# A change to a kernel

A Trainium2 kernel in raw Bass. Each change is traced through the code before it is run; then its result is given, and at the end why.

## The inputs

From the reference program:

~~~python
D_MODEL = 1024
BATCH = 1
SEQ = 256
DEPTH = 2
MIX_WIDTH = D_MODEL
HALF_W = MIX_WIDTH // 2
HEAD_DIM = 64
A_HEADS = HALF_W // (2 * HEAD_DIM)
A_QK_W = A_HEADS * 2 * HEAD_DIM
A_V_W = A_HEADS * 2 * HEAD_DIM
B_HEADS = HALF_W // HEAD_DIM
B_W = B_HEADS * HEAD_DIM
IDX_HEADS = 8
IDX_DIM = 32
DSA_TOPK = 256
C_HEADS = HALF_W // HEAD_DIM
C_W = C_HEADS * HEAD_DIM
MOBA_BLOCK = 256
MOBA_TOPK = 3
S5_GROUP_CH = 16
S5_GROUPS = HALF_W // S5_GROUP_CH
S5_STATE = 64
S5_W = S5_GROUPS * S5_GROUP_CH
ROPE_THETA = 500000.0
ROT_HEAD = HEAD_DIM // 4
ROT_IDX = IDX_DIM // 4
Q_BLOCK = 128
MOBA_QBLOCK = 64
N_GROUPS = 4
EXPERTS_PER_GROUP = 8
N_EXPERTS = N_GROUPS * EXPERTS_PER_GROUP
TOPK_FINE = 2
EXPERT_FF = 512
MOE_BLOCK = 128
NORM_EPS = 1e-6
N_EVEN = (DEPTH + 1) // 2
N_ODD = DEPTH // 2
EVEN_SPLIT = (A_QK_W, A_QK_W, A_V_W, B_W, B_W, B_W, IDX_HEADS * IDX_DIM, IDX_DIM, IDX_HEADS)
EVEN_IN = sum(EVEN_SPLIT)
ODD_SPLIT = (C_W, C_W, C_W, S5_W)
ODD_IN = sum(ODD_SPLIT)
~~~

The reference program's inputs, by name, type and shape:

~~~text
x: float32 [1, 256, 1024]
c: float32 [1, 1024]
ada_w: float32 [2, 1024, 6144]
ada_b: float32 [2, 6144]
moe_wg: float32 [2, 1024, 4]
moe_bg: float32 [2, 4]
moe_we: float32 [2, 1024, 32]
moe_be: float32 [2, 32]
moe_w1: float32 [2, 32, 1024, 512]
moe_w3: float32 [2, 32, 1024, 512]
moe_w2: float32 [2, 32, 512, 1024]
ev_w_in: float32 [1, 1024, 3368]
ev_w_out: float32 [1, 1024, 1024]
a_qn: float32 [1, 64]
a_kn: float32 [1, 64]
a_lq1: float32 [1, 64]
a_lk1: float32 [1, 64]
a_lq2: float32 [1, 64]
a_lk2: float32 [1, 64]
a_subln: float32 [1, 128]
b_qn: float32 [1, 64]
b_kn: float32 [1, 64]
b_idx_kn: float32 [1, 32]
od_w_in: float32 [1, 1024, 2048]
od_w_out: float32 [1, 1024, 1024]
c_qn: float32 [1, 64]
c_kn: float32 [1, 64]
s5_lam_re: float32 [1, 32, 64]
s5_lam_im: float32 [1, 32, 64]
s5_b_re: float32 [1, 32, 64, 16]
s5_b_im: float32 [1, 32, 64, 16]
s5_c_re: float32 [1, 32, 16, 64]
s5_c_im: float32 [1, 32, 16, 64]
s5_d: float32 [1, 32, 16]
s5_log_dt: float32 [1, 32]
s5_glu_w: float32 [1, 512, 512]
s5_glu_b: float32 [1, 512]
~~~

## The kernel

This version passes the check below. Parts that the changes do not touch are left out, as marked.

~~~python
from contextlib import ExitStack
import concourse.bass as bass
from concourse import mybir
F32 = mybir.dt.float32
I32 = mybir.dt.int32
ALU = mybir.AluOpType
ACT = mybir.ActivationFunctionType
AX = mybir.AxisListType.X
P = 128
D = 1024
KD = D // P
TOK = 256
TT = TOK // P
LAYERS = 2
NE, NG, EPG = 32, 4, 8
# ... lines 16 to 20 left out
HD = 64
# ... lines 22 to 31 left out
RING = 6
SLOT = 4096
IN0_ORDER = [6, 3, 4, 0, 1, 5, 2]
IN1_ORDER = [3, 0, 1, 2]
# ... lines 36 to 42 stand in the diff
N_MIX1 = N_MOE[0] + 3 * 32
N_ALL = N_MOE[1] + 3 * 32
def n_of(l, *what):
    return LOADS0.index(what) if l == 0 else N_MIX1 + LOADS1.index(what)
def stream():
    slot, fill, old, last, count = [], [], [], {}, [0] * RING
    for n in range(N_ALL):
        s = n % RING
        count[s] += 1
        slot.append(s)
        fill.append(count[s])
        old.append(last.get(s))
        last[s] = n
    return slot, fill, old
SLOT_OF, FILL_OF, OLD_OF = stream()
# ... lines 58 to 64 stand in the diff
    order = [(0, 0), (0, 1)]
    for e in range(1, NE):
        order += [(e, 0), (e, 1), (e - 1, 2)]
# ... lines 68 to 70 left out
def const_layout():
    at, n = {}, 0
# ... lines 73 to 75 left out
        at[name] = (n, n + w)
# ... lines 77 to 79 left out
def build(nc, a, cst_d, out_d):
    ctx = ExitStack()
    with ctx:
        def sb(name, shape, dt=F32):
            return ctx.enter_context(nc.sbuf_tensor(name, shape, dt))
        def sem(name):
            return ctx.enter_context(nc.semaphore(name))
        ring = sb("ring", [P, RING, SLOT])
        cst = sb("cst", [P, CONST_W])
        xT = sb("xT", [P, KD, TOK])
        hT = sb("hT", [P, KD, TOK])
        htok = sb("htok", [P, TT, D])
        modrow = sb("modrow", [P, 512])
        brow = sb("brow", [48 * LAYERS, P])
        modb = sb("modb", [P, LAYERS, 48])
        modc = sb("modc", [P, LAYERS, 48])
        crep = sb("crep", [P, KD, 32])
# ... lines 97 to 117 stand in the diff
        wt = sb("wt", [P, TT, PADE])
        cnti = sb("cnti", [P, LAYERS], I32)
        WORK = 14336
        work = sb("work", [P, WORK])
        def C(name):
            lo, hi = CONST_AT[name]
            return cst[:, lo:hi]
        ident, ones, tri = C("ident"), C("ones"), C("tri")
        class Carve:
            def __init__(self, at=0):
                self.at = at
            def __call__(self, *dims):
# ... lines 130 to 134 left out
                assert self.at <= WORK, self.at
# ... lines 136 to 139 left out
                return ap
        prow = work[0:1, 0:PROWS]
        c = Carve(TT * EV_IN)
# ... lines 143 to 153 stand in the diff
        at0 = c.at
        sqs = c(16, HD)
        c.at = at0
# ... lines 157 to 160 left out
        relu_sb = [htok[:, u_, :].rearrange("p (a b) -> p a b", a=4) for u_ in range(2)]
        c.at = TT * EV_IN + 16 * TOK
        PT = c(2, 4, P)
        c = Carve()
        z1 = c(TT, OD_QKV)
        uT = c(4, TOK)
        tmp16_1 = c(2, 16, 16)
# ... lines 168 to 180 stand in the diff
        Sd = c(4, GE * CH)
        Sw = c(4, GE * CH)
        SwT = c(2, 2, TOK)
# ... lines 184 to 188 left out
        ph = c(2, 2, TOK)
# ... lines 190 to 214 left out
        A4 = ctx.enter_context(nc.psum_tensor("A4", [P, 4, 512], F32))
        B4, B5, B6, B7 = (ctx.enter_context(nc.psum_tensor(f"B{i}", [P, 512], F32)) for i in (4, 5, 6, 7))
        TRB = [B6, B7]
        OB = [B4, B5]
        slot_full = [sem(f"slot_full{i}") for i in range(RING)]
        slot_used = sem("slot_used")
        in_cst, in_x, in_c, in_par, in_late = sem("in_cst"), sem("in_x"), sem("in_c"), sem("in_par"), sem("in_late")
        in_brow, par_rows, par_ready = sem("in_brow"), sem("param_rows"), sem("params_ready")
        s_dve, s_act, s_pool = sem("dve_chain"), sem("act_chain"), sem("pool_chain")
        x_tr = sem("x_transposed")
        x_ev = sem("output_rows")
        c_exp, c_silu, c_tr, c_ready = sem("c_exp"), sem("c_silu"), sem("c_transposed"), sem("c_ready")
        ada_done = sem("ada_rows_done")
        sq_ready, ssq_done, var_ready, sd_ready, h_ready = (sem(n) for n in ("sq_ready", "ssq_done", "var_ready", "sd_ready", "h_ready"))
        proj_done, z_ready = sem("proj_done"), sem("z_ready")
        ms_ready, sq_root = sem("ms_ready"), sem("sq_root")
        tr_done, tr_ev = sem("tr_done"), sem("tr_evacuated")
        qk_ready = sem("qk_ready")
        idx_s, idx_relu, idx_acc_s = sem("idx_logits"), sem("idx_relu"), sem("idx_accumulated")
        score, score_read, negmax, expd, attn_ready = (sem(n) for n in ("score", "score_read", "negmax", "exp_done", "attn_ready"))
        pv_done, o_ready = sem("pv_done"), sem("o_ready")
        wout_done, x_upd = sem("wout_done"), sem("x_updated")
        lam_s, lam_e = sem("lam_sums"), sem("lam_exps")
        logit_done, route_d, route_e, mask_ready, rank_done = (sem(n) for n in (
            "logit_done", "route_diff", "route_exp", "mask_ready", "rank_done"))
        class MoeSems:
            def __init__(self, tag):
                def own(name):
                    return sem(name + tag)
# ... lines 244 to 258 left out
        more_full = [[sem(f"more_full{l}_{m}") for m in range(3)] for l in range(LAYERS)]
        ranks_down = [sem(f"ranks_lowered{l}") for l in range(LAYERS)]
        cnt_ready = sem("chunks_counted")
        more_over = sem("more_steps_over")
        out_s = sem("out_written")
        p5_tr, p5_dt, p5_arg, p5_sc, p5_bt, p5_lam = (sem(n) for n in ("s5_lam_T", "s5_dt", "s5_arg", "s5_sincos", "s5_bt_in", "s5_turns"))
# ... lines 265 to 270 stand in the diff
        def slot(n):
            return SLOT_OF[n]
        def fills(n):
            return 16 * FILL_OF[n]
        def used_after(n):
            if n < N_MIX1:
                return n + 1
            return N_MOE[0] + sum(what[0] != "tab" for what in LOADS1[:n - N_MIX1 + 1])
# ... lines 279 to 284 left out
        def slot4(n):
            return ring[:, slot(n), :].rearrange("p (k n) -> p k n", k=4)
        L0_UNITS = [(1, b, t) for t in range(TT) for b in range(4)] + [(0, b, t) for t in range(TT) for b in range(4)]
        L1_UNITS = [(2, b, t) for t in range(TT) for b in range(4)]
        N0, N1 = len(L0_UNITS), len(L1_UNITS)
        LAG_PT, LAG_PV = 3, 4
        ADA1_COLS_AT = 1
# ... lines 292 to 298 stand in the diff
            if j == ADA1_COLS_AT:
                ORDER.append("ada1c0")
        ORDER += ["oB0", "oB1", "oA0", "oA1", "h0_0", "h0_1", "h0_2", "h0_3", "ada1r1", "ada1c1", "ada1r2", "ada1c2",
                  "C0", "C1", "C2", "C3"]
        ORDER += [f"p{N0 + j}" for j in range(N1)] + ["oC0", "oC1", "h1_0", "h1_1", "h1_2", "h1_3"]
        U = {name: u for u, name in enumerate(ORDER)}
# ... lines 305 to 307 left out
        def more_chunks(eng, l, body, before=None, after=None):
# ... lines 309 to 320 left out
        def _(sp):
            def slot_free(n):
# ... lines 323 to 325 left out
                for l in range(LAYERS):
                    if 0 <= old - N_MOE[l] < 3 * NE:
                        e, m = MOE_ORDER[old - N_MOE[l]]
# ... lines 329 to 335 stand in the diff
                slot_free(n)
                sp.dma_start(dst, src).then_inc(slot_full[slot(n)], 16)
            def load_mixer(l):
                w_in, w_out = (a["ev_w_in"], a["ev_w_out"]) if l == 0 else (a["od_w_in"], a["od_w_out"])
                for q, what in enumerate(LOADS0 if l == 0 else LOADS1):
                    n = q + (0, N_MIX1)[l]
                    if what[0] == "ada":
                        r, q4 = divmod(what[2], 4)
                        load(n, slot_rows(n), a["ada_w"][what[1], 256 * q4:256 * q4 + 256, 2048 * r:2048 * r + 2048]
                             .rearrange("(k p) n -> p k n", p=P))
                    elif what[0] == "in":
                        ch = (IN0_ORDER, IN1_ORDER)[l][what[1]]
                        w = min(512, EV_IN - 512 * ch) if l == 0 else 512
# ... lines 349 to 356 stand in the diff
                        load(n, slot4(n), w_out[0, 512 * what[1]:512 * what[1] + 512, :].rearrange("(k p) n -> p k n", p=P))
            def load_moe(l):
# ... lines 359 to 364 left out
                def more_loads(gb, i):
                    for j in range(GE):
                        for m, w in enumerate((w1, w3, w2)):
                            sp.wait_ge(more[l].y, gb * GE + (j + 1))
                            src = w[bass.ds(i * GE + (NE * l + j), 1)].rearrange("e p n -> p (e n)")
                            sp.dma_start(ring[:, slot(m), :], src).then_inc(more_full[l][m], 16)
                def ring_empty(c):
                    sp.wait_ge(main.y, NE * (l + 1) + 1)
                def ring_free(c):
                    sp.wait_ge(more[l].y, c * NE + (NE + 1))
                    sp.sem_inc(more_over, 1)
                more_chunks(sp, l, more_loads, before=ring_empty, after=ring_free)
            sp.dma_start(cst[:, :], cst_d).then_inc(in_cst, 16)
            sp.dma_start(htok[:, :, :], a["x"][0].rearrange("(t p) d -> p t d", p=P)).then_inc(in_x, 16)
# ... lines 379 to 382 left out
        def _(pe):
            def full(n):
                pe.wait_ge(slot_full[slot(n)], fills(n))
            units = [0]
            def pass_bank(name):
                u = units[0]
                assert ORDER[u] == name, (ORDER[u], name)
                units[0] += 1
                if u >= 2:
                    pe.wait_ge(tr_ev, u - 1)
                return TRB[u % 2]
            def tr_unit(name, parts, waits=()):
                for s, v in waits:
                    pe.wait_ge(s, v)
                bank = pass_bank(name)
# ... lines 398 to 400 left out
                ins.then_inc(tr_done, 1)
# ... lines 402 to 414 left out
            def ada_rows(l, r):
                bank = pass_bank(f"ada{l}r{r}")
                ada_part(bank, l, r, range(KD))
                pe.nop().then_inc(tr_done, 1)
# ... lines 419 to 434 left out
            def project0(ch, n, done):
                full(n)
                w = min(512, EV_IN - 512 * ch)
                for t in range(TT):
                    if done + t >= 2:
                        pe.wait_ge(z_ready, done + t - 1)
                    bank = OB[t]
# ... lines 442 to 477 left out
            def att_pv(base, j, s, b, t):
                pe.wait_ge(tr_ev, U[f"p{base + j}"] + 1)
# ... lines 480 to 502 left out
            def out_proj(l, cc):
# ... lines 504 to 507 left out
                for b in range(4):
                    for k in range(4):
                        for f in (2 * b, 2 * b + 1):
                            ins = pe.matmul(A4[:, b, TOK * (f % 2):TOK * (f % 2) + TOK],
                                            slot4(n)[:, k, P * f:P * f + P], hT[:, 4 * cc + k, :],
                                            start=(cc == 1 and k == 0 and f % 2 == 0), stop=(cc == 0 and k == 3),
                                            skip_group_check=True)
# ... lines 515 to 524 left out
            def moe(l):
# ... lines 526 to 597 left out
                pe.wait_ge(tr_ev, U[f"h{l}_3"] + 1)
# ... lines 599 to 644 left out
            pe.transpose(B4[:, 0:KD], ctmp[:, :], ident[0:KD, 0:KD]).then_inc(c_tr, 1)
            for t in range(TT):
                for h in range(2):
                    tr_unit(f"x{2 * t + h}", [htok[:, t, 512 * h + P * b:512 * h + P * b + P] for b in range(4)], [(in_x, 16)])
            for b in range(4):
                sum_squares(0, b)
            tr_unit("bias", [brow[:, :]], [(in_brow, 16)])
            parameter_rows()
# ... lines 653 to 658 stand in the diff
                    pe.wait_ge(idx_relu, 2)
                for half in range(2):
                    w = P * (t + 1)
                    for m in range(4):
                        ins = pe.matmul(A4[:, m, TOK * half:TOK * half + w], idxT[32 * m:32 * m + 32, half, P * t:P * t + P],
# ... lines 664 to 666 left out
            for q, ch in enumerate(IN0_ORDER):
# ... lines 668 to 671 left out
                if q == 2:
                    ada_columns(0, 1)
                    for t in range(TT):
                        tr_unit(f"idx{t}", [z0[:, t, 3072:3200], z0[:, t, 3200:3328], ikrep[:, t, :]], [(qk_ready, t + 1)])
                if q == 3:
                    pe.wait_ge(par_ready, 1)
# ... lines 678 to 688 stand in the diff
                            tr_unit(f"B{2 * t + h}", [z0[:, t, 1536 + 512 * h + P * b:1536 + 512 * h + P * b + P] for b in range(4)],
                                    [(qk_ready, 3 + t)])
                    index_logits(1)
            ada_rows(1, 0)
            for t in range(TT):
                for h in range(2):
                    tr_unit(f"A{2 * t + h}", [z0[:, t, 512 * h + P * b:512 * h + P * b + P] for b in range(4)], [(qk_ready, 5 + t)])
            pe.wait_ge(idx_relu, 4)
            pe.wait_ge(z_ready, 14)
            pe.wait_ge(tr_ev, U["A3"] + 1)
# ... lines 699 to 702 left out
            for s, name in ((1, "oB"), (0, "oA")):
                for t in range(TT):
                    tr_unit(f"{name}{t}", [htok[:, t, 512 * s + P * b:512 * s + P * b + P] for b in range(4)],
                            [(o_ready, 3 - 2 * s + t)])
                pe.wait_ge(tr_ev, U[f"{name}1"] + 1)
                out_proj(0, s)
            moe(0)
            for b in range(4):
                sum_squares(2, b)
# ... lines 712 to 738 stand in the diff
                pe.wait_ge(z_ready, 14 + f)
                for k in range(KD):
                    ins = pe.matmul(B5[:, 0:TOK], slot8(n)[:, k, P * f:P * f + P], hT[:, k, :],
# ... lines 742 to 751 left out
            bank = pass_bank("ada1r1")
# ... lines 753 to 760 left out
            pe.nop().then_inc(tr_done, 1)
# ... lines 762 to 770 left out
            def gate(j):
# ... lines 772 to 785 left out
                pe.wait_ge(tr_ev, U["C3"] + 1)
            pe.wait_ge(tr_ev, U["C1"] + 1)
# ... lines 788 to 792 left out
            pe.wait_ge(tr_ev, U["oC1"] + 1)
            out_proj(1, 0)
            moe(1)
            for h in range(2):
                pe.wait_ge(x_upd, 12 + 2 * (h + 1))
                for t in range(TT):
                    bank = (B4, B5, B6, B7)[2 * h + t]
# ... lines 800 to 803 left out
        def _(dve):
            count = [0]
            def link(ins):
                count[0] += 1
                ins.then_inc(s_dve, 1)
                dve.wait_ge(s_dve, count[0])
            def tt(out, a0, a1, op):
                link(dve.tensor_tensor(out, a0, a1, op))
# ... lines 812 to 815 left out
            def tell(s, n=1):
                dve.nop().then_inc(s, n)
# ... lines 818 to 827 left out
            def add_bias(l, lo, hi, done):
                dve.wait_ge(tr_ev, U[done] + 1)
# ... lines 830 to 852 left out
            def rope(v, t, n, half, cn, sn, tmp):
                cc = C(cn).rearrange("p (t a) -> p t a", t=2)[:, t, :].unsqueeze(1).to_broadcast([P, n, 2 * half])
                ss = C(sn).rearrange("p (t a) -> p t a", t=2)[:, t, :].unsqueeze(1).to_broadcast([P, n, 2 * half])
                ta, tb = tmp[:, 0, 0:n, 0:2 * half], tmp[:, 1, 0:n, 0:2 * half]
# ... lines 857 to 871 left out
            def softmax_unit(base, j, s, b, t, buf, pr):
# ... lines 873 to 877 left out
                src = A4[:, 2 * (u % 2):2 * (u % 2) + 2, 0:w]
# ... lines 879 to 929 left out
            def route(l):
# ... lines 931 to 974 left out
                n_tok, n_more = small[:, 250:251], small[:, 251:252]
                link(dve.tensor_reduce(n_tok, B5[:, 2 * NE:3 * NE], AX, ALU.max))
                ts(n_more, n_tok, CH + 0.5, None, ALU.is_ge)
# ... lines 978 to 983 stand in the diff
                dbase, ebase, mbase = l * NP5 * GROUPS, l * NE, l * TT * GROUPS
                def matrices(sm, col, g, made):
                    io = C("iota").unsqueeze(1).to_broadcast([P, GE, CH])
                    for t in range(TT):
                        r = rankm[:, t, bass.ds(col, GE)].unsqueeze(2).to_broadcast([P, GE, CH])
                        dve.tensor_tensor(Sd[:, g, t, :].rearrange("p (e s) -> p e s", e=GE), io, r, ALU.is_equal).then_inc(sm.mat, 1)
# ... lines 990 to 995 left out
                def copy_dispatched(sm, g, part, before, bank=B4):
                    dve.wait_ge(sm.disp, before + 1)
                    dst = xgT[:, g, 2 * part:2 * part + 2, :] if part < 4 else SwT[:, g, :, :]
                    dve.tensor_copy(dst, bank[:, :].rearrange("p (a b) -> p a b", a=2)).then_inc(sm.disp_ev, 1)
# ... lines 1000 to 1034 left out
                def lower_ranks(c):
                    dve.tensor_scalar(rankm[:, :, :], rankm[:, :, :], float(CH), None, ALU.subtract).then_inc(ranks_down[l], 1)
# ... lines 1037 to 1055 left out
            dve.tensor_copy(crep[:, :, :], B4[:, 0:KD].unsqueeze(2).to_broadcast([P, KD, 32])).then_inc(c_ready, 1)
            dve.wait_ge(tr_ev, U["x3"] + 1)
            for b in range(4):
                square(b)
            dve.wait_ge(tr_ev, U["bias"] + 1)
            up = modb[:, :, :].rearrange("p l (w c) -> p (l w) c", w=2)[:, :, 8:16]
# ... lines 1062 to 1074 stand in the diff
                ik = z0[:, t, 3328:3360]
                tt(sqs[:, 0, 0:32], ik, ik, ALU.mult)
                ms = small[:, 0:1]
                link(dve.tensor_reduce(ms, sqs[:, 0, 0:32], AX, ALU.add))
# ... lines 1079 to 1082 left out
                rope(ik.unsqueeze(1), t, 1, 4, "ic", "is", tmp16)
                link(dve.tensor_copy(ikrep[:, t, :].rearrange("p (r d) -> p r d", r=4), ik.unsqueeze(1).to_broadcast([P, 4, 32])))
                tell(qk_ready)
            dve.wait_ge(lam_e, 1)
            tt(lamt[:, 4:5], lamt[:, 2:3], lamt[:, 3:4], ALU.subtract)
# ... lines 1088 to 1094 stand in the diff
            tt(q(TH), q(LIM), q(DT), ALU.mult)
            tt(q(ARG), q(LRE), q(DT), ALU.mult)
            ts(q(K), q(TH), 1.0 / TWO_PI, None, ALU.mult)
            ts(q(K), q(K), MAGIC, None, ALU.add)
            ts(q(K), q(K), -MAGIC, None, ALU.add)
            stt(q(TURN), q(K), -C1, q(TH), ALU.mult, ALU.add)
            stt(q(TURN), q(K), -C2, q(TURN), ALU.mult, ALU.add)
            ts(q(TURN), q(TURN), 1.0 / TWO_PI, None, ALU.mult)
            ts(q(TC), q(TURN), 0.25, None, ALU.add)
            for x in (TURN, TC):
                y = T1
                ts(q(T1), q(x), MAGIC, None, ALU.add)
                ts(q(T1), q(T1), -MAGIC, None, ALU.add)
                tt(q(x), q(x), q(T1), ALU.subtract)
            tell(p5_arg)
# ... lines 1110 to 1115 stand in the diff
            tt(q(DEN), q(T1), q(T2), ALU.add)
            link(dve.reciprocal(q(DEN), q(DEN)))
            tt(q(T1), q(ABR), q(LRE), ALU.mult)
            tt(q(T2), q(ABI), q(LIM), ALU.mult)
            tt(q(CRE), q(T1), q(T2), ALU.add)
            tt(q(CRE), q(CRE), q(DEN), ALU.mult)
            tt(q(T1), q(ABI), q(LRE), ALU.mult)
            tt(q(T2), q(ABR), q(LIM), ALU.mult)
            tt(q(CIM), q(T1), q(T2), ALU.subtract)
            tt(q(CIM), q(CIM), q(DEN), ALU.mult)
            cre = q(CRE).unsqueeze(2).to_broadcast([P, 16, 16])
            cim = q(CIM).unsqueeze(2).to_broadcast([P, 16, 16])
            tt(Bbar[:, 0], s5b[:, 0], cre, ALU.mult)
            tt(Btmp, s5b[:, 1], cim, ALU.mult)
            tt(Bbar[:, 0], Bbar[:, 0], Btmp, ALU.subtract)
# ... lines 1131 to 1140 stand in the diff
            def set_norm(s, zr, col):
                for t in range(TT):
                    dve.wait_ge(z_ready, zr - 1 + t)
                    norm_rope(z0[:, t, col:col + SETW].rearrange("p (h d) -> p h d", h=16), t, s, sqs, tmp16)
            set_norm(1, 6, 1536)
            for t in range(TT):
                w = P * (t + 1)
                acc = selb[:, t, 0:w]
                for u in range(2 * t, 2 * t + 2):
                    dve.wait_ge(idx_relu, u + 1)
                    for m in range(4):
                        h = 4 * (u % 2) + m
                        prev = C("cb2")[:, 2 * P - w:2 * P] if h == 0 else acc
                        stt(acc, relu_sb[u % 2][:, m, 0:w], z0[:, t, 3360 + h:3361 + h], prev, ALU.mult, ALU.add)
                    tell(idx_acc_s)
                m8 = small[:, 240:248]
                for _ in range(TOPK // 8):
                    link(dve.max(m8, acc))
                    link(dve.match_replace(acc, m8, acc, SENT))
# ... lines 1160 to 1167 stand in the diff
                    softmax_unit(0, j, *units[j], sc_sb, prob)
                if j - 1 >= 8:
                    combine_unit(j - 1, *units[j - 1][1:])
                if j in (3 + LAG_PV, 7 + LAG_PV):
                    out_rows(0, (j - 3 - LAG_PV) // 4, 1, j - LAG_PV + 1, 512)
            out_rows_a(0, 12)
            out_rows_a(1, 16)
            residual(0, 0)
# ... lines 1176 to 1216 stand in the diff
                    s5_rows(q4 - 1)
            def c_norm(t):
# ... lines 1219 to 1222 left out
            dve.wait_ge(y5_read, 4)
# ... lines 1224 to 1226 left out
            dve.tensor_tensor(w0, w0, y5, ALU.mult).then_inc(tanh_in, 1)
# ... lines 1228 to 1230 left out
            dve.tensor_tensor(gy, w0, y5, ALU.mult).then_inc(gy_ready, 1)
# ... lines 1232 to 1235 left out
            dve.tensor_tensor(hT[:, 4:8, :], gy, vv[:, 1], ALU.mult).then_inc(yo_ready, 1)
# ... lines 1237 to 1241 left out
            for h in range(2):
                for t in range(TT):
                    dve.wait_ge(x_tr, 2 * h + t + 1)
                    dve.tensor_copy(htok[:, t, 512 * h:512 * h + 512], (B4, B5, B6, B7)[2 * h + t][:, :]).then_inc(x_ev, 1)
        @block.scalar
        def _(act):
            count = [0]
            def link(ins):
                count[0] += 1
                ins.then_inc(s_act, 1)
                act.wait_ge(s_act, count[0])
# ... lines 1253 to 1260 left out
            def passed(name):
# ... lines 1262 to 1264 left out
                act.wait_ge(tr_done, u + 1)
                return TRB[u % 2]
            def tr_evac(name, dst, nb):
                src = passed(name)[:, 0:P * nb].rearrange("p (a b) -> p a b", a=nb)
                act.copy(dst, src).then_inc(tr_ev, 1)
            def ada_evac(l, what):
                if what[0] == "r":
                    act.copy(modrow[:, :], passed(f"ada{l}{what}")[:, :]).then_inc(tr_ev, 1)
                else:
                    r = int(what[1])
                    act.copy(modc[:, l, 16 * r:16 * r + 16].rearrange("p (g b) -> p g b", g=4),
                             passed(f"ada{l}{what}")[:, :].rearrange("p (b g x) -> p g b x", b=4, g=4)[:, :, :, 0]).then_inc(tr_ev, 1)
# ... lines 1277 to 1282 left out
            def att_exp(base, j, s, b, t, buf, pr):
# ... lines 1284 to 1286 left out
                if j >= 2:
                    act.wait_ge(tr_done, U[f"p{u - 2}"] + 1)
# ... lines 1289 to 1306 left out
            def moe(l):
                for h in range(2):
                    for t in range(TT):
                        src = passed(f"h{l}_{2 * h + t}")[:, :].rearrange("p (q k) -> p q k", k=KD)
                        act.copy(htok[:, t, :].rearrange("p (k q) -> p q k", k=KD)[:, 64 * h:64 * h + 64, :], src).then_inc(tr_ev, 1)
# ... lines 1312 to 1324 left out
                for q in range(NE + 1):
                    if q < NE:
                        silu(main, q, ebase + q)
                    if q:
# ... lines 1329 to 1337 stand in the diff
                            act.wait_ge(tab_out[b], 16 * (k // STAGED))
                        act.activation(piece, ph[:, v], ACT.Sin, scale=SIN_SCALE).then_inc(tab_done, 1)
                        act.wait_ge(tab_done, k + 2)
                        act.dma_start(tab_d[:, v, 2 * TOK * u:2 * TOK * u + 2 * TOK], piece.rearrange("p a b -> p (a b)")).then_inc(tab_out[b], 16)
                def more_experts(gb, i):
                    for j in range(GE):
                        e1 = gb * GE + j
# ... lines 1345 to 1352 left out
            act.copy(modb[:, :, :].rearrange("p l c -> p (l c)"), passed("bias")[:, 0:48 * LAYERS]).then_inc(tr_ev, 1)
# ... lines 1354 to 1356 left out
            def z_evac(q, t):
# ... lines 1358 to 1360 left out
                act.copy(z0[:, t, 512 * ch:512 * ch + w], OB[t][:, 0:w]).then_inc(z_ready, 1)
            def index_relu(u):
                t, half, w = u // 2, u % 2, P * (u // 2 + 1)
# ... lines 1364 to 1366 left out
                act.activation(relu_sb[u % 2][:, :, 0:w], A4[:, :, TOK * half:TOK * half + w], ACT.Relu).then_inc(idx_relu, 1)
            for q in range(7):
                for t in range(TT):
                    z_evac(q, t)
                if q == 0:
                    act.wait_ge(lam_s, 1)
                    act.activation(lamt[:, 2:4], lamt[:, 0:2], ACT.Exp).then_inc(lam_e, 1)
                    root(1, small[:, 0:1])
                    root(2, small[:, 0:1])
                if q == 1:
                    ada_evac(0, "r1")
                    act.copy(s5p[:, 0:2, :], passed("lam")[:, 0:32].rearrange("p (a b) -> p a b", a=2)).then_inc(tr_ev, 1)
                    act.activation(s5p[:, 2, :], logdt[:, :], ACT.Exp).then_inc(p5_dt, 1)
# ... lines 1380 to 1382 left out
                    act.activation(s5p[:, 10, :], s5p[:, 8, :], ACT.Sin, scale=SIN_SCALE).then_inc(p5_sc, 1)
                if q == 2:
                    ada_evac(0, "c1")
                    for t in range(TT):
                        tr_evac(f"idx{t}", idxT[:, 0:3, P * t:P * t + P], 3)
                    root(3, small[:, 0:16])
                    root(4, small[:, 0:16])
                if q == 3:
                    index_relu(0)
# ... lines 1392 to 1401 stand in the diff
                            tr_evac(f"B{2 * t + h}", qkT0[:, 8 + 4 * h:12 + 4 * h, P * t:P * t + P], 4)
                    index_relu(2)
                    index_relu(3)
                if q >= 5:
                    root(q, small[:, 0:16])
# ... lines 1407 to 1423 left out
            for f in range(4):
                act.wait_ge(proj_done, 15 + f)
                act.copy(uT[:, f, :], B5[:, 0:TOK]).then_inc(z_ready, 1)
# ... lines 1427 to 1435 left out
            for t in range(TT):
                if t:
                    act.wait_ge(tanh_in, 1)
                    act.activation(vv[:, 0], vv[:, 0], ACT.Tanh, scale=GELU_C).then_inc(tanh_out, 1)
# ... lines 1440 to 1454 left out
            for h in range(2):
                for t in range(TT):
                    act.wait_ge(x_ev, 2 * h + t + 1)
                    act.dma_start(out_d[0, P * t:P * t + P, 512 * h:512 * h + 512], htok[:, t, 512 * h:512 * h + 512]).then_inc(out_s, 16)
            act.wait_ge(out_s, 64)
        @block.gpsimd
        def _(pool):
            count = [0]
            def link(ins):
                count[0] += 1
                ins.then_inc(s_pool, 1)
                pool.wait_ge(s_pool, count[0])
            at = 0
            for name, w in PARAMS:
                pool.dma_start(prow[:, at:at + w], a[name][0:1, :]).then_inc(in_par, 16)
                at += w
            pool.wait_ge(h_ready, 2)
            for dst, src, slow in S5_PARAMS:
                pool.dma_start(dst, src, allow_slow_non_contiguous=slow).then_inc(in_s5, 16)
            pool.wait_ge(z_ready, 6)
            for dst, src, slow in LATE_PARAMS:
# ... lines 1476 to 1494 stand in the diff
                        chained(pool.tensor_scalar(phr, phr, -MAGIC, None, ALU.add))
                        if v == 0:
                            chained(pool.tensor_tensor(ph[:, v], ph[:, v], phr, ALU.subtract))
                            pool.nop().then_inc(ph_ready, 1)
                        else:
                            pool.tensor_tensor(ph[:, v], ph[:, v], phr, ALU.subtract).then_inc(ph_ready, 1)
                    assert step[0] <= K
# ... lines 1502 to 1521 left out
    for cn, sn, rot in (("rc", "rs", 16), ("ic", "is", 8)):
# ... lines 1523 to 1544 left out
~~~

## The check

Each version is built for the chip and then run in the instruction-level simulator with its race detector on. The run must end, and the outputs must be finite and agree with the reference within bounds. A version can fail by a data race, a semaphore race, a deadlock, NaN or inf, wrong values, a read of memory that it has not written, or a refusal by the build. The simulator fills memory that was never written with NaN and refuses most reads of bytes that still belong to an earlier tile.

## Change 1, to the kernel above

~~~diff
--- before.py
+++ after.py
@@ -36,7 +36,7 @@
 LOADS0 = ([("ada", 0, j) for j in range(4)] + [("in", 0), ("in", 1)] + [("ada", 0, j) for j in range(4, 8)]
           + [("in", 2), ("in", 3)] + [("ada", 0, j) for j in range(8, 12)] + [("in", 4), ("in", 5), ("in", 6)]
           + [("ada", 1, j) for j in range(4)] + [("out", 1), ("out", 0)])
-LOADS1 = ([("in", 0), ("tab", 0), ("tab", 1), ("in", 1)] + [("ada", 1, j) for j in (4, 5)] + [("in", 2)]
+LOADS1 = ([("in", 0), ("tab",), ("in", 1)] + [("ada", 1, j) for j in (4, 5)] + [("in", 2)]
           + [("ada", 1, j) for j in (6, 7)] + [("in", 3)] + [("ada", 1, j) for j in range(8, 12)]
           + [("glu",), ("out", 1), ("out", 0)])
 N_MOE = [len(LOADS0), len(LOADS0) + 3 * 32 + len(LOADS1)]
@@ -58,7 +58,8 @@
 CH = 64
 GE = 4
 GROUPS = NE // GE
-TURNS = NE // (2 * GE)
+TURNS = 2
+STEPS = TOK // 2
 NP5 = 5
 PADE = NE + 2 * GE
 def moe_order():
@@ -97,21 +98,22 @@
         crow = sb("crow", [KD, P])
         ctmp = sb("ctmp", [KD, P])
         PROWS = 6 * HD + 32 + 2 * HD + 4 * HD
-        prm = sb("prm", [P, PROWS])
+        KEPT = 8 * HD + 32
+        prm = sb("prm", [P, KEPT])
         gqk = prm[:, 0:6 * HD].rearrange("p (s m d) -> p s m d", s=3, m=2)
         gidx = prm[:, 6 * HD:6 * HD + 32]
         subln = prm[:, 6 * HD + 32:8 * HD + 32]
-        lrow = prm[:, 8 * HD + 32:12 * HD + 32].rearrange("p (m d) -> p m d", m=4)
         lamt = sb("lamt", [P, 8])
         wge = sb("wge", [P, LAYERS, KD, NG + NE])
         bge = sb("bge", [P, LAYERS, NG + NE])
         s5row = sb("s5row", [32, P])
         logdt = sb("logdt", [P, 16])
-        BT = sb("BT", [P, 2, 4, P])
-        CT = sb("CT", [P, 3, 4, P])
+        BT = sb("BT", [P, 2, 2, 4, P])
+        CT = sb("CT", [P, 2, 4, P])
+        K0 = sb("K0", [P, 4, 32])
         s5d = sb("s5d", [P, 4])
         glub = sb("glub", [P, 4])
-        s5p = sb("s5p", [P, 24, 16])
+        s5p = sb("s5p", [P, 20, 16])
         rstd = sb("rstd", [P, TOK])
         small = sb("small", [P, 256])
         rankm = sb("rankm", [P, TT, PADE])
@@ -143,11 +145,11 @@
         s5b = c(2, 16, 16)
         s5c = c(2, 4, HD)
         Bbar = c(2, 16, 16)
-        Bd = c(2, 16, 32)
-        Cd = c(2, 4, P)
+        Bd = c(4, 16, 32)
         Btmp = c(16, 16)
         c = Carve()
         z0 = c(TT, EV_IN)
+        Cd = z0[:, :, 1024:1536].rearrange("p v (q s) -> p v q s", q=4)
         qkT0 = c(16, TOK)
         idxT = c(4, TOK)
         selb = c(TT, TOK)
@@ -168,13 +170,16 @@
         sqs1 = c(16, HD)
         vv = c(2, 4, TOK)
         gy = c(4, TOK)
-        tab_d = nc.dram_tensor("s5_tables", (P, 2, 16 * TOK), F32, kind="Internal").ap()
-        STAGED = 4
-        mm = htok[:, :, :].rearrange("p t (a b) -> p t a b", b=TOK)
+        tab_d = nc.dram_tensor("s5_tables", (P, 2, 16 * STEPS), F32, kind="Internal").ap()
+        STAGED, PIECES = 4, 8
+        mm = htok[:, :, :].rearrange("p t (h a b) -> p (t h) a b", h=2, b=STEPS)
+        hh = vv.rearrange("p s a b -> p s (a b)").rearrange("p s (v a b) -> p s v a b", v=2, b=STEPS)
+        v5 = gy.rearrange("p a b -> p (a b)").rearrange("p (v a b) -> p v a b", v=2, b=STEPS)
         y5 = c(4, TOK)
         qkT1 = c(8, TOK)
         sc_sb1 = uT.rearrange("p (a b) c -> p a b c", a=2)
         prob1 = c(2, 2, TOK)
+        CaT = prob1.rearrange("p a b c -> p (a b c)").rearrange("p (v q s) -> p v q s", v=2, q=4)
         PT1 = c(2, 4, P)
         c = Carve()
         xgT = c(2, KD, GE * CH)
@@ -265,6 +270,7 @@
         ph_ready, tab_ready, bu_done, bu_read, prod_ready, y5_done, tab_used = (sem(n) for n in (
             "phase_ready", "tab_ready", "bu_done", "bu_read", "prod_ready", "y5_done", "tab_used"))
         tab_out = [sem(f"table_written{b}") for b in range(4)]
+        adv_ready = sem("s5_advanced")
         y5_read, tab_done, in_s5 = sem("y5_read"), sem("tables_written"), sem("in_s5")
         tanh_in, tanh_out, gy_ready, glu_done, sig_ready, yo_ready = (sem(n) for n in (
             "tanh_in", "tanh_out", "gy_ready", "glu_done", "sig_ready", "yo_ready"))
@@ -292,7 +298,7 @@
         GATE_AT = 1
         PROJ1 = [(0, 0), (0, 1), (1, 0), (1, 1), (2, 0), (2, 1)]
         ORDER = ["x0", "x1", "x2", "x3", "bias", "ada0r0", "ada0c0", "ada0r1", "lam", "ada0c1", "idx0", "idx1",
-                 "ada0r2", "bt0", "bt1", "ct0", "ct1", "ada0c2", "B0", "B1", "B2", "B3", "ada1r0", "A0", "A1", "A2", "A3"]
+                 "ada0r2", "bt0", "bt1", "bt2", "bt3", "ct0", "ct1", "k0", "ada0c2", "B0", "B1", "B2", "B3", "ada1r0", "A0", "A1", "A2", "A3"]
         for j in range(N0 + LAG_PT):
             if 0 <= j - LAG_PT < N0:
                 ORDER.append(f"p{j - LAG_PT}")
@@ -329,7 +335,7 @@
                         sp.wait_ge(main.ab if m < 2 else main.y, NE * l + e + 1 + m // 2)
                         return
                 if old >= N_MIX1 and LOADS1[old - N_MIX1][0] == "tab":
-                    sp.wait_ge(prod_ready, 8)
+                    sp.wait_ge(prod_ready, 4)
                     return
                 sp.wait_ge(slot_used, used_after(old))
             def load(n, dst, src):
@@ -349,8 +355,8 @@
                         load(n, slot8(n)[:, :, 0:w], w_in[0, :, 512 * ch:512 * ch + w].rearrange("(k p) n -> p k n", p=P))
                     elif what[0] == "tab":
                         for b in range(STAGED):
-                            sp.wait_ge(tab_out[b], 16 * (16 // STAGED))
-                        load(n, ring[:, slot(n), :], tab_d[:, what[1], :])
+                            sp.wait_ge(tab_out[b], 16 * (PIECES // STAGED))
+                        load(n, ring[:, slot(n), :], tab_d.rearrange("p v n -> p (v n)"))
                     elif what[0] == "glu":
                         load(n, slot8(n)[:, 0:4, :], a["s5_glu_w"][0].rearrange("(k p) n -> p k n", p=P))
                     else:
@@ -653,6 +659,16 @@
             pe.wait_ge(c_ready, 1)
             ada_rows(0, 0)
             ada_columns(0, 0)
+            def direct_term():
+                bank = pass_bank("k0")
+                pe.wait_ge(tr_ev, U["ct1"] + 1)
+                for v in range(2):
+                    for q4 in range(4):
+                        for jj in range(4):
+                            ins = pe.matmul(bank[32 * jj:32 * jj + 32, 32 * q4:32 * q4 + 32], Bd[:, v, 4 * q4 + jj, :],
+                                            CT[:, v, q4, 32 * jj:32 * jj + 32], start=(v == 0 and q4 == 0), stop=(v == 1),
+                                            skip_group_check=True)
+                ins.then_inc(tr_done, 1)
             def index_logits(t):
                 pe.wait_ge(tr_ev, U["idx1"] + 1)
                 if t:
@@ -678,11 +694,12 @@
                     index_logits(0)
                     ada_rows(0, 2)
                 if q == 4:
-                    for v in range(2):
+                    for v in range(4):
                         tr_unit(f"bt{v}", [Bd[:, v, 4 * q4:4 * q4 + 4, :].rearrange("p a b -> p (a b)") for q4 in range(4)],
                                 [(p5_bt, 1)])
                     for v in range(2):
                         tr_unit(f"ct{v}", [Cd[:, v, q4, :] for q4 in range(4)])
+                    direct_term()
                     ada_columns(0, 2)
                     for t in range(TT):
                         for h in range(2):
@@ -712,27 +729,34 @@
             pe.wait_ge(h_ready, 6)
             pe.wait_ge(x_upd, 8)
             def s5_input(q4):
-                if q4:
-                    pe.wait_ge(bu_read, q4)
+                if q4 > 1:
+                    pe.wait_ge(bu_read, q4 - 1)
+                for v in range(2):
+                    at = TOK * (q4 % 2) + STEPS * v
+                    for step in range(2):
+                        for jj in range(4):
+                            ins = pe.matmul(A4[:, jj, at:at + STEPS], BT[32 * jj:32 * jj + 32, 1 - step, v, q4, :],
+                                            uT[32 * jj:32 * jj + 32, q4, step:TOK:2], start=(step == 0), stop=(step == 1),
+                                            skip_group_check=True)
+                ins.then_inc(bu_done, 1)
+            def s5_output(q4):
+                if q4 > 1:
+                    pe.wait_ge(y5_read, q4 - 1)
+                at = TOK * (q4 % 2)
+                for jj in range(4):
+                    pe.matmul(B4[32 * jj:32 * jj + 32, at:at + STEPS], K0[32 * jj:32 * jj + 32, q4, :],
+                              uT[32 * jj:32 * jj + 32, q4, 0:TOK:2], start=True, stop=False, skip_group_check=True)
+                pe.wait_ge(adv_ready, 1)
+                pe.wait_ge(prod_ready, q4 + 1)
                 for v in range(2):
                     for jj in range(4):
-                        ins = pe.matmul(A4[:, jj, TOK * v:TOK * v + TOK],
-                                        BT[32 * jj:32 * jj + 32, v, q4, :], uT[32 * jj:32 * jj + 32, q4, :],
-                                        start=True, stop=True)
-                ins.then_inc(bu_done, 1)
-            def s5_output(q4):
-                if q4:
-                    pe.wait_ge(y5_read, q4)
-                for half in range(2):
-                    src = (mm, vv)[half]
-                    pe.wait_ge(prod_ready, 2 * q4 + half + 1)
-                    for v in range(2):
-                        for jj in range(4):
-                            which = (0, 1)[v] if half == 0 else 2
-                            ins = pe.matmul(B4[32 * jj:32 * jj + 32, 0:TOK], CT[:, which, q4, 32 * jj:32 * jj + 32],
-                                            src[:, v, jj, :], start=(half == 0 and v == 0), stop=(half == 1 and v == 1),
-                                            skip_group_check=True)
-                    ins.then_inc(y5_done, 1)
+                        pe.matmul(B4[32 * jj:32 * jj + 32, at + 1:at + STEPS], CaT[:, v, q4, 32 * jj:32 * jj + 32],
+                                  hh[:, q4 % 2, v, jj, 0:STEPS - 1], start=False, stop=(v == 1), skip_group_check=True)
+                for v in range(2):
+                    for jj in range(4):
+                        ins = pe.matmul(B4[32 * jj:32 * jj + 32, at + STEPS:at + TOK], CT[:, v, q4, 32 * jj:32 * jj + 32],
+                                        hh[:, q4 % 2, v, jj, :], start=(v == 0), stop=(v == 1), skip_group_check=True)
+                ins.then_inc(y5_done, 1)
             n = n_of(1, "in", 0)
             full(n)
             for f in range(4):
@@ -978,6 +1002,18 @@
                 for q in range(2, MORE + 1):
                     stt(n_more, n_tok, q * CH + 0.5, n_more, ALU.is_ge, ALU.add)
                 dve.tensor_copy(cnti[:, l:l + 1], n_more).then_inc(cnt_ready, 1)
+            def advanced_outputs():
+                dve.wait_ge(tr_ev, U["ct1"] + 1)
+                c_re, c_im, a_re, a_im = (x[:, v].rearrange("p q (j c) -> p (q j) c", j=4) for x in (CT, CaT) for v in range(2))
+                are, aim = (s5p[:, n, :].unsqueeze(2).to_broadcast([P, 16, 32]) for n in (18, 12))
+                ta, tb = (mm[:, 2 * h:2 * h + 2].rearrange("p h a b -> p (h a b)")[:, 0:512].rearrange("p (j c) -> p j c", c=32) for h in range(2))
+                dve.tensor_tensor(ta, c_re, are, ALU.mult)
+                tt(tb, c_im, aim, ALU.mult)
+                tt(a_re, ta, tb, ALU.add)
+                dve.tensor_tensor(ta, c_im, are, ALU.mult)
+                tt(tb, c_re, aim, ALU.mult)
+                link(dve.tensor_tensor(a_im, ta, tb, ALU.subtract))
+                tell(adv_ready)
             def moe(l):
                 dve.memset(hid[0:64, :, :], 0.0)
                 route(l)
@@ -1062,13 +1098,14 @@
             ts(up, up, 1.0, None, ALU.add)
             dve.wait_ge(par_rows, 1)
             dve.tensor_copy(prm[:, 0:512], A4[:, 0, :])
-            link(dve.tensor_copy(prm[:, 512:PROWS], A4[:, 1, 0:PROWS - 512]))
+            dve.tensor_copy(prm[:, 512:KEPT], A4[:, 1, 0:KEPT - 512])
+            lp = small[:, 0:256].rearrange("p (a b) -> p a b", a=4)
+            link(dve.tensor_copy(lp, A4[:, 1, KEPT - 512:PROWS - 512].rearrange("p (a b) -> p a b", a=4)))
             tell(par_ready)
+            tt(lp[:, 0:4:2, :], lp[:, 0:4:2, :], lp[:, 1:4:2, :], ALU.mult)
+            link(dve.tensor_reduce(lamt[:, 0:2], lp[:, 0:4:2, :], AX, ALU.add))
+            tell(lam_s)
             norm_modulate(0)
-            lp = small[:, 64:192].rearrange("p (a b) -> p a b", a=2)
-            tt(lp, lrow[:, 0:4:2, :], lrow[:, 1:4:2, :], ALU.mult)
-            link(dve.tensor_reduce(lamt[:, 0:2], lp, AX, ALU.add))
-            tell(lam_s)
             for t in range(TT):
                 dve.wait_ge(z_ready, t + 1)
                 iq = z0[:, t, 3072:3328].rearrange("p (h d) -> p h d", h=8)
@@ -1088,7 +1125,7 @@
             ts(lamt[:, 4:5], lamt[:, 4:5], 0.2, None, ALU.add)
             def q(n):
                 return s5p[:, n, :]
-            LRE, LIM, DT, TH, ARG, MAG, K, TURN, TC, SN, CS, ABR, ABI, DEN, CRE, CIM, T1, T2 = range(18)
+            LRE, LIM, DT, TH, ARG, MAG, K, TURN, TC, SN, CS, ABR, ABI, DEN, CRE, CIM, T1, T2, AR, MAG2 = range(20)
             dve.wait_ge(in_s5, 16 * N_S5)
             dve.wait_ge(tr_ev, U["lam"] + 1)
             dve.wait_ge(p5_dt, 1)
@@ -1110,6 +1147,8 @@
             dve.wait_ge(p5_sc, 1)
             tt(q(ABR), q(MAG), q(CS), ALU.mult)
             tt(q(ABI), q(MAG), q(SN), ALU.mult)
+            tt(q(AR), q(MAG), q(CS), ALU.mult)
+            tt(q(MAG2), q(MAG), q(MAG), ALU.mult)
             ts(q(ABR), q(ABR), -1.0, None, ALU.add)
             tt(q(T1), q(LRE), q(LRE), ALU.mult)
             tt(q(T2), q(LIM), q(LIM), ALU.mult)
@@ -1131,10 +1170,20 @@
             tt(Bbar[:, 1], s5b[:, 1], cre, ALU.mult)
             tt(Btmp, s5b[:, 0], cim, ALU.mult)
             tt(Bbar[:, 1], Bbar[:, 1], Btmp, ALU.add)
+            are = q(AR).unsqueeze(2).to_broadcast([P, 16, 16])
+            aim = q(ABI).unsqueeze(2).to_broadcast([P, 16, 16])
+            aB = s5b
+            tt(aB[:, 0], Bbar[:, 0], are, ALU.mult)
+            tt(Btmp, Bbar[:, 1], aim, ALU.mult)
+            tt(aB[:, 0], aB[:, 0], Btmp, ALU.subtract)
+            tt(aB[:, 1], Bbar[:, 1], are, ALU.mult)
+            tt(Btmp, Bbar[:, 0], aim, ALU.mult)
+            tt(aB[:, 1], aB[:, 1], Btmp, ALU.add)
             link(dve.memset(Bd, 0.0))
             for v in range(2):
                 for gp in range(2):
-                    link(dve.tensor_copy(Bd[64 * gp:64 * gp + 64, v, :, 16 * gp:16 * gp + 16], Bbar[64 * gp:64 * gp + 64, v]))
+                    dve.tensor_copy(Bd[64 * gp:64 * gp + 64, v, :, 16 * gp:16 * gp + 16], Bbar[64 * gp:64 * gp + 64, v])
+                    link(dve.tensor_copy(Bd[64 * gp:64 * gp + 64, 2 + v, :, 16 * gp:16 * gp + 16], aB[64 * gp:64 * gp + 64, v]))
                 for gp in range(2):
                     ts(Cd[:, v, :, 64 * gp:64 * gp + 64], s5c[:, v], C("par")[:, gp:gp + 1], (1.0, -1.0)[v], ALU.mult, ALU.mult)
             tell(p5_bt)
@@ -1160,8 +1209,6 @@
                 ts(acc, acc, SENT, -BIG, ALU.not_equal, ALU.mult)
                 tt(acc, acc, C("cb2")[:, 2 * P - w:2 * P], ALU.add)
             set_norm(0, 10, 0)
-            dve.wait_ge(tr_ev, U["ct1"] + 1)
-            link(dve.tensor_scalar(CT[:, 1], CT[:, 0], -1.0, None, ALU.mult))
             units = L0_UNITS
             for j in range(N0 + 1):
                 if j < N0:
@@ -1176,41 +1223,44 @@
             norm_modulate(1)
             moe(0)
             for b in range(STAGED):
-                dve.wait_ge(tab_out[b], 16 * (16 // STAGED))
+                dve.wait_ge(tab_out[b], 16 * (PIECES // STAGED))
             norm_modulate(2)
             def s5_quad(q4):
                 dve.wait_ge(bu_done, q4 + 1)
-                cs, sn = (ring[:, slot(n_of(1, "tab", v)), 4 * TOK * q4:4 * TOK * q4 + 4 * TOK].rearrange("p (j t) -> p j t", t=TOK)
-                          for v in range(2))
-                bur, bui = A4[:, :, 0:TOK], A4[:, :, TOK:2 * TOK]
-                if q4:
-                    dve.wait_ge(y5_done, 2 * q4 - 1)
+                cs, sn = (ring[:, slot(n_of(1, "tab")), 2048 * v + 4 * STEPS * q4:2048 * v + 4 * STEPS * q4 + 4 * STEPS]
+                          .rearrange("p (j t) -> p j t", t=STEPS) for v in range(2))
+                at = TOK * (q4 % 2)
+                bur, bui = A4[:, :, at:at + STEPS], A4[:, :, at + STEPS:at + TOK]
                 dve.tensor_tensor(mm[:, 0], cs, bur, ALU.mult)
-                tt(mm[:, 1], sn, bui, ALU.mult)
-                if q4:
-                    dve.wait_ge(y5_done, 2 * q4)
-                tt(vv[:, 0], mm[:, 0], mm[:, 1], ALU.add)
-                dve.tensor_tensor(mm[:, 0], cs, bui, ALU.mult)
-                dve.tensor_tensor(mm[:, 1], sn, bur, ALU.mult).then_inc(bu_read, 1)
+                dve.tensor_tensor(mm[:, 1], sn, bui, ALU.mult)
+                dve.tensor_tensor(mm[:, 2], cs, bui, ALU.mult)
+                dve.tensor_tensor(mm[:, 3], sn, bur, ALU.mult).then_inc(bu_read, 1)
                 dve.wait_ge(bu_read, q4 + 1)
-                tt(vv[:, 1], mm[:, 0], mm[:, 1], ALU.subtract)
+                dve.tensor_tensor(v5[:, 0], mm[:, 0], mm[:, 1], ALU.add)
+                tt(v5[:, 1], mm[:, 2], mm[:, 3], ALU.subtract)
                 for v in range(2):
                     for jj in range(4):
-                        mg = s5p[:, MAG, 4 * q4 + jj:4 * q4 + jj + 1].to_broadcast([P, TOK])
-                        ins = dve.tensor_tensor_scan(vv[:, v, jj, :], mg, vv[:, v, jj, :], 0.0, ALU.mult, ALU.add)
+                        mg = s5p[:, MAG2, 4 * q4 + jj:4 * q4 + jj + 1].to_broadcast([P, STEPS])
+                        ins = dve.tensor_tensor_scan(v5[:, v, jj, :], mg, v5[:, v, jj, :], 0.0, ALU.mult, ALU.add)
                 link(ins)
-                dve.tensor_tensor(mm[:, 0], cs, vv[:, 0], ALU.mult)
-                dve.tensor_tensor(mm[:, 1], sn, vv[:, 1], ALU.mult).then_inc(prod_ready, 1)
-                dve.wait_ge(prod_ready, 2 * q4 + 1)
-                dve.tensor_tensor(vv[:, 0], sn, vv[:, 0], ALU.mult)
-                dve.tensor_tensor(vv[:, 1], cs, vv[:, 1], ALU.mult).then_inc(prod_ready, 1)
+                dve.tensor_tensor(mm[:, 0], cs, v5[:, 0], ALU.mult)
+                dve.tensor_tensor(mm[:, 1], sn, v5[:, 1], ALU.mult)
+                dve.tensor_tensor(mm[:, 2], sn, v5[:, 0], ALU.mult)
+                tt(mm[:, 3], cs, v5[:, 1], ALU.mult)
+                if q4 > 1:
+                    dve.wait_ge(y5_done, q4 - 1)
+                dve.tensor_tensor(hh[:, q4 % 2, 0], mm[:, 0], mm[:, 1], ALU.subtract)
+                dve.tensor_tensor(hh[:, q4 % 2, 1], mm[:, 2], mm[:, 3], ALU.add).then_inc(prod_ready, 1)
+                dve.wait_ge(prod_ready, q4 + 1)
             def s5_rows(q4):
-                dve.wait_ge(y5_done, 2 * q4 + 2)
-                ins = dve.scalar_tensor_tensor(y5[:, q4, :], uT[:, q4, :], s5d[:, q4:q4 + 1], B4[:, 0:TOK], ALU.mult, ALU.add)
-                ins.then_inc(y5_read, 1)
-            for v in range(2):
-                n = n_of(1, "tab", v)
-                dve.wait_ge(slot_full[slot(n)], fills(n))
+                dve.wait_ge(y5_done, q4 + 1)
+                at = TOK * (q4 % 2)
+                pairs = [x[:, q4, :].rearrange("p (j s) -> p s j", s=2) for x in (y5, uT)]
+                dve.scalar_tensor_tensor(pairs[0], pairs[1], s5d[:, q4:q4 + 1], B4[:, at:at + TOK].rearrange("p (s j) -> p s j", s=2),
+                                         ALU.mult, ALU.add).then_inc(y5_read, 1)
+            advanced_outputs()
+            n = n_of(1, "tab")
+            dve.wait_ge(slot_full[slot(n)], fills(n))
             for q4 in range(4):
                 s5_quad(q4)
                 if q4:
@@ -1329,9 +1379,9 @@
                         copy_y(main, q - 1, ebase + q - 1)
                     if q < NE:
                         copy_hidT(main, q, ebase + q)
-                    if l == 0 and q % 2 == 1:
-                        u, v = q // 4, q // 2 % 2
-                        k, b = q // 2, q // 2 % STAGED
+                    if l == 0 and q % 4 == 1:
+                        k, b = q // 4, q // 4 % STAGED
+                        u, v = k // 2, k % 2
                         piece = hT[:, 2 * b:2 * b + 2, :]
                         act.wait_ge(ph_ready, k + 1)
                         if k >= STAGED:
@@ -1392,10 +1442,11 @@
                     index_relu(1)
                     ada_evac(0, "r2")
                 if q == 4:
+                    for v in range(4):
+                        tr_evac(f"bt{v}", BT[:, v // 2, v % 2], 4)
                     for v in range(2):
-                        tr_evac(f"bt{v}", BT[:, v], 4)
-                    for v in range(2):
-                        tr_evac(f"ct{v}", CT[:, 2 * v], 4)
+                        tr_evac(f"ct{v}", CT[:, v], 4)
+                    tr_evac("k0", K0[:, :, :].rearrange("p a b -> p (a b)").unsqueeze(1), 1)
                     ada_evac(0, "c2")
                     for t in range(TT):
                         for h in range(2):
@@ -1476,19 +1527,19 @@
                 pool.dma_start(dst, src, allow_slow_non_contiguous=slow).then_inc(in_late, 16)
             TURN = 7
             pool.wait_ge(x_upd, 4)
-            time = C("time").unsqueeze(1).to_broadcast([P, 2, TOK])
+            time = C("time")[:, 0:TOK:2].unsqueeze(1).to_broadcast([P, 4, STEPS])
             K = 7
             with pool.Fori(0, TURNS) as i:
                 for u in range(2):
                     pool.wait_ge(tab_done, i * 4 + (2 * u + 1))
-                    turn = s5p[:, TURN, bass.ds(i * 4 + 2 * u, 2)].unsqueeze(2).to_broadcast([P, 2, TOK])
+                    turn = s5p[:, TURN, bass.ds(i * 8 + 4 * u, 4)].unsqueeze(2).to_broadcast([P, 4, STEPS])
                     step = [0]
                     def chained(ins):
                         step[0] += 1
                         ins.then_inc(s_pool, 1)
                         pool.wait_ge(s_pool, i * (2 * K) + (K * u + step[0]))
                         pool.sem_inc(more_over, 1)
-                    chained(pool.tensor_tensor(ph[:, 1], time, turn, ALU.mult))
+                    chained(pool.tensor_tensor(ph[:, 1].rearrange("p a b -> p (a b)").rearrange("p (a b) -> p a b", b=STEPS), time, turn, ALU.mult))
                     chained(pool.tensor_scalar(ph[:, 0], ph[:, 1], 0.25, None, ALU.add))
                     for v in range(2):
                         chained(pool.tensor_scalar(phr, ph[:, v], MAGIC, None, ALU.add))
~~~

### Trace

1. Hunks in order:
 - LOADS1: one `("tab",)` load instead of two.
 - TURNS=2, STEPS=128.
 - prm shrinks to 544 columns. BT becomes [P,2,2,4,P], CT [P,2,4,P], K0 is new, s5p has 20 rows.
 - Bd grows to 4 parts; Cd moves into `z0[:, :, 1024:1536]`.
 - tab_d is halved. mm stays a view of htok in a new shape; hh becomes a view of vv, v5 of gy, CaT of prob1.
 - New semaphore adv_ready. ORDER gains bt2, bt3, k0.
 - SP waits are `prod_ready, 4` and `16 * (PIECES // STAGED)`.
 - PE: direct_term, s5_input, s5_output.
 - DVE: advanced_outputs, lambda sums through small, AR/MAG2, aB, s5_quad, s5_rows.
 - ACT: pieces at `q % 4 == 1`, new evacuations. Pool: four turns per step.

2. Ring. LOADS0 has 25 entries, so N_MIX1=121. LOADS1 falls from 17 to 16, so N_MOE[1]=137 and N_ALL=233. Tab is n=122, slot 2, and is overwritten by n=128 (ada 7) after `prod_ready, 4`. Previously n=128 (ada 6) was the first load to wait on a table. Could PE need n=128 before the S5 outputs end? The earlier ring already withheld ada 6 and ada 7 until S5 ended, and the PE call order is unchanged, so no new cycle appears. `used_after(123)` = 25+2 = 27, with tab excluded by `what[0] != "tab"`.

3. Table production. ACT runs q=1,5,...,29, so k=0..7, with u=k//2 and v=k%2. Destination columns 512u..512u+512 reach 2048 = 16*STEPS. Pool has (i,u) = (0,0), (0,1), (1,0), (1,1), with turn bases 0, 4, 8, 12. It waits for tab_done 1, 3, 5, 7. ACT's `tab_done, k + 2` implies one unseen initial increment, as before. Each tab_out reaches 32 in two rounds; k=4 waits for 16 on b=0. SP and DVE wait for 32. Chained steps per u are 2+3+2=7=K. The load is 4096 columns, exactly SLOT.

4. Lambda and parameters. PROWS=800, KEPT=544; A4 bank 1 columns 0:32 go to prm and 32:288 to small[0:256]. Products of rows 0·1 and 2·3 land in rows 0 and 2, and are reduced into lamt[0:2]. par_ready follows a linked DVE wait after the last A4 read. Earlier lam_s only releases ACT's Exp sooner, and lamt is complete by then.

5. Work space. The first carve loses Cd (1024) and gains 1024 in Bd, so Btmp keeps its place. Cd sits in chunk 2 of z0, which IN0_ORDER projects last (q=6). ct transposes are at q=4 on PE; z_evac(6) follows a later projection, and PE matmuls finish in program order. Does direct_term read Bd after qkT0 overwrites it? The B evacuations need tr_done counts beyond k0's, so Bd is still intact.

6. aB reuses s5b after its last read by linked operations. aB real = Bre·AR − Bim·ABI; aB imaginary = Bim·AR + Bre·ABI. AR is copied from MAG·CS before `ts(q(ABR), ..., -1.0`. Highest row is 19, which fits 20. BT index v//2 holds B at 0 and aB at 1; s5_input takes `1 - step`, so even samples meet aB and odd samples B.

7. Units. PE order bt0..3, ct0, ct1, k0, ada0c2 equals ORDER and ACT's order. direct_term waits for `U["ct1"] + 1` after ACT has been given everything it needs. In each quadrant jj, start occurs only at v=0, q4=0. Other q4 columns find clear bits and overwrite, and v=1 adds. All 128 columns of four quadrants are written before the evacuation. CT[1] carries −Cim, so K0 is Re(CB).

8. advanced_outputs: a_re = c_re·are + c_im·aim, and a_im = c_im·are − c_re·aim, which match Ca with the negated imaginary part. s5p index 4q+j matches "(q j)". Scratch ta and tb lie in htok's two halves, 512 columns each. norm_modulate(2) stands after PE's sum_squares(2), hence after PE's moe(0). tab_out waits also retire Pool's and ACT's table work before CaT is written. PE reads CaT only after `adv_ready, 1`.

9. s5_input. q4=0 uses columns 0:256 of A4 banks, q4=1 uses 256:512, q4=2 waits for bu_read 1, q4=3 for 2. The second v's start clears bits only after the first v's sum is finished. Each row tile jj keeps to its own bank. Question: PE at q4=1 may write the same banks that DVE reads for q4=0. Bytes are disjoint, but the Trainium skill's PSUM page says two engines in one bank and quadrant collide on silicon, different columns included. So this is a real hazard if the check tracks banks. index_logits also writes halves of each A4 bank while index_relu reads per half. Its increment and wait are left out, so it suggests a byte-level check without proving one.

10. s5_quad. mm[0..3] are written, then read after `bu_read, q4 + 1`. v5 is scanned with MAG2 over 128 steps. hh[q4%2] is reused at q4=2 after y5_done 1 and at q4=3 after 2, matching s5_output(0) and (1). PE no longer reads mm, so dropping the old y5_done waits is sound. Rotation at even times gives phase 2j·θ; any constant offset cancels. hh real = cs·vr − sn·vi and imaginary = sn·vr + cs·vi. prod_ready reaches 4 after the last ring read.

11. s5_output. K0 starts columns at:at+128; CaT adds to at+1:at+128 from hh 0:127. Only then does CT start at+128:at+256, and it clears bits of sums already complete. Column `at` has K0 alone, with h before time zero being zero. Its stop flag is never set; last_mm has no hardware effect, and the group check is skipped. Reuse at q4=2 waits for y5_read 1. s5_rows interleaves s=0 even and s=1 odd correctly. K0's four row tiles share B4 but lie in different quadrants.

12. Later users: gy and vv are rewritten after `y5_read, 4`. prob1 is refilled from layer 1 scores, which PE issues after its S5 outputs.

13. Space: BT +4096, CT −2048, K0 +512, s5p −256, prm −1024, net +1280 bytes. Printed tensors without cst come to roughly 207,800 of about 212,800 bytes. CONST_W is left out, so the total cannot be formed.

14. Weighing: sums, shapes, counts and ring order close. The riskiest access is the half-bank overlap of step 9. Its bytes are closed by `bu_read, q4 - 1`, and its bank sharing is closed by no line. Second is the SBUF margin. The forecast is a pass, with a bank conflict as the main alternative.

Verdict before the run: it passes the check (chance of passing: 75 in 100).

### Result

The version failed with a data race.

~~~text
PsumBankConflict: PSUM bank conflict (core 0): DVE READ(A4) and the earlier PE WRITE(A4) both use PSUM bank 0, partitions 0-31, and nothing orders them: the earlier instruction is PE instruction #1889 and engine DVE is only synchronized with PE instructions through #1880.
Prior Instruction I-3477 :  PE Matmult out=[dt.float32@A4_set+256:[[2048, 128], [1, 128]]] in=[dt.float32@work_set+3328:[[14336, 32], [2, 128]], dt.float32@BT_set+1152:[[2048, 32], [1, 128]]] start_tensor_calc=True stop_tensor_calc=False tile_size=(32, 128) tile_position=(0, 0) 
Current Instruction I-7175 : DVE TensorTensor wait:S[bu_done]>=1 out=[dt.float32@htok_set:[[2048, 128], [1, 512]]] in=[dt.float32@ring_set+8192:[[24576, 128], [1, 512]], dt.float32@A4_set:[[2048, 128], [512, 4], [1, 128]]] op=AluOpType.mult 
~~~

## Trying a fix

Step 9 found it: `BT_set+1152` and `A4_set+256` identify `s5_input(1)`, PE #1889, while DVE's quad 0 read is synchronized only through #1880. The repair must wait for `bu_read` at every reuse. `s5_output(1)` and `s5_rows(0)` share B4 likewise, so `y5_read` needs the same count.

~~~diff
--- before.py
+++ after.py
@@ -730,6 +730,6 @@
             pe.wait_ge(x_upd, 8)
             def s5_input(q4):
-                if q4 > 1:
-                    pe.wait_ge(bu_read, q4 - 1)
+                if q4:
+                    pe.wait_ge(bu_read, q4)
                 for v in range(2):
                     at = TOK * (q4 % 2) + STEPS * v
@@ -741,6 +741,6 @@
                 ins.then_inc(bu_done, 1)
             def s5_output(q4):
-                if q4 > 1:
-                    pe.wait_ge(y5_read, q4 - 1)
+                if q4:
+                    pe.wait_ge(y5_read, q4)
                 at = TOK * (q4 % 2)
                 for jj in range(4):
~~~

Each PE write to A4 or B4 now follows DVE's last read of the preceding quad. No wait cycle forms: `bu_read` comes from the preceding quad, and `y5_read` needs only that quad's output plus the current input. Both counts equal the original ones. The first K0 write to B4 no longer waits for `prod_ready`, so an earlier B4 reader in left-out lines could surface. SBUF space is unchanged but unverified. A pass is likely. Chance of passing: 84 in 100.

The patched version passed the check.

The run confirms both waits together; it was not run on a chip. The patch cures the fault. It gives up the overlap of PE's next quad with DVE's reads of A4 and B4, so the column halves no longer buy one. No run tested the B4 hunk alone, and the first K0 write raised no report. SBUF space is indeed unchanged, but "unverified" is false of it: the failing version had already been built and reached the simulator.

## Why change 1 failed

The deciding rule, in the message and in the Trainium skill's PSUM page, goes by bank and quadrant: halves of a bank are disjoint bytes, not separate banks. Before change 1, `if q4: pe.wait_ge(bu_read, q4)` protected A4, since `bu_read` rises on the fourth product, its last reader. Change 1 made this `if q4 > 1` with the count `q4 - 1`: `s5_input(1)` waits for no read of quad 0, and `s5_input(2)` and `s5_input(3)` do not wait for the reads of the quad just before them.

A chip would be harmed if the accesses overlap in time: that page gives a PSUM_COLLISION error and mostly wrong data for the colliding reader, disjoint columns included.

The trace in hindsight. Step 9 found the pair and the rule, then turned away from it. It said of `index_logits` that "it suggests a byte-level check without proving one", although the increment and the ACT wait there are left out, so nothing showed an unordered overlap in the passing code. The bank and quadrant rule, which step 9 itself had cited, should have decided. Step 14 admitted that the bank sharing was "closed by no line" and still forecast a pass.

Step 11 passed B4 with "Reuse at q4=2 waits for y5_read 1" and never asked about q4 = 1. The printed code settles that case even without the PE call order: DVE calls `s5_rows(q4 - 1)` after `s5_quad(q4)`, so `prod_ready` 2 lets `s5_output(1)` write B4 before or during the read of `s5_rows(0)`. Its other half is read, in the same bank and quadrants.

The recounted ring numbers and the net 1280 bytes hold. The patched version has neither flaw.

To carry over. When a change double-buffers PSUM by column halves and relaxes a wait by one trip, check each write against the other engine's reads by bank and quadrant, first at the trip that now has no wait. Between two engines, disjoint columns of one bank and quadrant close nothing.
